# A change to a kernel

A Trainium2 kernel in raw Bass. Each change is traced through the code before it is run; then its result is given, and at the end why.

## The inputs

From the reference program:

~~~python
D_MODEL = 1024
BATCH = 1
SEQ = 256
DEPTH = 4
N_MIXERS = 3
HEAD_DIM = 64
N_HEADS = 12
MIX_WIDTH = N_HEADS * HEAD_DIM
N_MEM = 256
N_MEM_HEADS = 4
MEM_WIDTH = N_MEM_HEADS * HEAD_DIM
ROPE_DIM = HEAD_DIM // 4
ROPE_THETA = 500000.0
POS_OFFSET_RANGE = 8192
IDX_HEADS = 8
IDX_DIM = 64
TOPK_MAX = 256
QBLOCK_A = 64
DIL_PAIRS = ((128, 1), (512, 4), (2048, 16))
B_GROUP_HEADS = 4
B_V_DIM = MIX_WIDTH // B_GROUP_HEADS
MOBA_BLOCK = 256
MOBA_TOPK = 3
QBLOCK_C = 16
D_FF = -(-8 * D_MODEL // (3 * 256)) * 256
ALPHA = (2 * DEPTH) ** 0.25
BETA = (8 * DEPTH) ** -0.25
LN_EPS = 1e-5
WIDTH_A = 3 * MIX_WIDTH + IDX_HEADS * IDX_DIM + IDX_HEADS + IDX_DIM + MEM_WIDTH
WIDTH_BC = 3 * MIX_WIDTH + MEM_WIDTH
DEPTH_2 = 2
RW_HEADS = 8
RW_HEAD = 64
RW_DIM = RW_HEADS * RW_HEAD
RW_LORA_W = 64
RW_LORA_A = 64
RW_LORA_G = 128
RW_SPLITS = [RW_DIM, 2 * RW_DIM, 3 * RW_DIM, 3 * RW_DIM + RW_LORA_W,
             3 * RW_DIM + RW_LORA_W + RW_LORA_A]
SG_GROUPS = 4
SG_CHUNK = 128
def setup_inputs(seed=0):
    out = dict(first_inputs(seed))
    for name, value in second_inputs(seed + 1).items():
        if name != "x":
            out[name + "_2"] = value
    return out
def setup_inputs(seed=0):
    import zlib
    import numpy as np
    out = dict(_drawn_inputs(seed))
    spreads = {}
    factors = {'mem_ln_g': 8.0,
     'mem_ln_b': 5.239,
     'idx_kn_g': 6.04,
     'idx_kn_b': 8.0,
     'rw_w2_2': 8.0,
     'rw_a0_2': 2.786,
     'rw_k_k_2': 6.945,
     'rw_k_a_2': 4.851,
     'rw_gn_g_2': 8.0,
     'rw_gn_b_2': 8.0,
     'sg_ln_g_2': 8.0,
     'sg_ln_b_2': 8.0,
     'mla_q_norm_2': 8.0,
     'mla_kv_norm_2': 8.0,
     'moe_b_group_2': 8.0,
     'moe_b_expert_2': 8.0}
    for name, (base, spread) in spreads.items():
        noise = np.random.default_rng([zlib.crc32(name.encode()), seed]).standard_normal(out[name].shape)
        drawn = base * np.exp(spread * noise) if base else spread * noise
        out[name] = jnp.asarray(drawn.astype(out[name].dtype))
    for name, factor in factors.items():
        out[name] = (out[name] * factor).astype(out[name].dtype)
    return out
~~~

## The kernel

This version passes the check below. Parts that the changes do not touch are left out, as marked.

~~~python
import math
from contextlib import ExitStack, contextmanager
import numpy as np
import concourse.bass as bass
from concourse import mybir
ALU = mybir.AluOpType
ACT = mybir.ActivationFunctionType
AX = mybir.AxisListType
F32 = mybir.dt.float32
I32 = mybir.dt.int32
U32 = mybir.dt.uint32
P = 128
D = 1024
SEQ = 256
NT = SEQ // P
KD = D // P
MASKED = -1.0e30
TAKEN = -2.0e30
LN_EPS = 1e-5
DEPTH = 4
HEADS, DH = 12, 64
MIX = HEADS * DH
MEM_HEADS = 4
ROPE_HALF = DH // 8
ROPE_THETA = 500000.0
IDX_HEADS = 8
TOPK = SEQ // 4
WIDTH_A = 3 * MIX + IDX_HEADS * DH + IDX_HEADS + DH + MEM_HEADS * DH
WIDTH_BC = 3 * MIX + MEM_HEADS * DH
D_FF = -(-8 * D // (3 * 256)) * 256
ALPHA = (2 * DEPTH) ** 0.25
DILATIONS = (1, 4, 16)
DIL_WINDOW = 128
DEPTH_2 = 2
ALPHA_2 = (2 * DEPTH_2) ** 0.25
RW_HEADS, RW_DIM = 8, 512
RW_CHUNK = 64
RW_SHIFT = 3 * RW_DIM + 64 + 64 + 128
RW_GN_EPS = 64e-5
SG_GROUPS = 4
AB_IN = RW_SHIFT + 1024
MLA_HEADS = 16
MLA_IN = 256 + 256 + 32
RMS_EPS = 1e-6
XA_HEADS = 4
GROUPS, PER_GROUP = 4, 8
EXPERTS = GROUPS * PER_GROUP
MOE_FF = 512
PAIRS = EXPERTS // 2
PLACES = P // 2
COLUMNS = EXPERTS + 2
RING = 12
SLOT = 2048
FFN_UNITS = D_FF // (2 * P)
FFN_HELD = 3
FIRST_LAYERS = DEPTH
SECOND_LAYERS = DEPTH_2
ROOTS = NT * (1 + 2 * FIRST_LAYERS + len(range(0, FIRST_LAYERS, 3)) + 3 * SECOND_LAYERS
              + 3 * len(range(0, SECOND_LAYERS, 2)) + len(range(1, SECOND_LAYERS, 2)))
LAYER_NORMS = 1 + 2 * FIRST_LAYERS + 3 * SECOND_LAYERS
AB_GATE = (1792 + 512, 512)
AB_UNIT = (1792, 512)
AB_LORA = (1536, 256)
AB_KEYS, AB_QUERIES, AB_VALUES = (512, 512), (0, 512), (1024, 512)
AB_MIXED = (AB_LORA, AB_KEYS, AB_QUERIES, AB_VALUES)
CONST_PARTS = [("ident", P), ("causal", NT * SEQ), ("dilated", 3 * NT * SEQ), ("inv_freq", ROPE_HALF),
# ... lines 67 to 69 left out
CONST_AT = {}
for _name, _size in CONST_PARTS:
    CONST_AT[_name] = (sum(n for _, n in CONST_PARTS[:len(CONST_AT)]), _size)
CONST_WIDTH = sum(n for _, n in CONST_PARTS)
ROUTER_PARTS = ("numbers", "places", "one", "earlier", "all")
ROUTER_CONST = 640
def router_const(name):
    lo = ROUTER_CONST + CONST_AT[name][0] - CONST_AT["numbers"][0]
    return slice(lo, lo + CONST_AT[name][1])
def shape_constants():
    c = np.zeros((P, CONST_WIDTH), np.float32)
    def put(name, a):
        at, n = CONST_AT[name]
        c[:, at:at + n] = np.asarray(a, np.float32).reshape(P, n)
    p = np.arange(P)
    q = p[:, None, None] + P * np.arange(NT)[None, :, None]
    k = np.arange(SEQ)[None, None, :]
    put("ident", np.eye(P))
    put("causal", np.where(k <= q, 0.0, MASKED))
    put("dilated", np.stack([np.where((k <= q) & ((q - k) % r == 0) & (q - k <= r * DIL_WINDOW), 0.0, MASKED)
                             for r in DILATIONS], axis=1))
    put("inv_freq", np.tile(np.float32(ROPE_THETA) ** (-np.arange(ROPE_HALF, dtype=np.float32) / ROPE_HALF), (P, 1)))
# ... lines 92 to 103 left out
    put("numbers", np.tile(np.arange(EXPERTS), (P, 1)))
    put("places", np.tile(np.arange(PLACES), (P, 1)))
# ... lines 106 to 110 left out
    def __init__(self, sem, ahead=0):
        self.sem = sem
        self.n = -ahead
        self.turn = None
    def skip(self, k=1):
        self.n += k
    def next(self, k=1):
        self.n += k
        return self.value()
    def due(self):
        self.n += 1
        return self.turn is not None or self.n > 0
    def value(self):
        if self.turn is None:
            return self.n
        i, per = self.turn
        assert self.n > 0
        return i * per + self.n
@contextmanager
def rounds(eng, count, per):
    first = {t: t.n for t in per}
    with eng.Fori(0, count) as i:
        for t, k in per.items():
            t.turn = (i, k)
        yield i
        for t, k in per.items():
            assert t.n - first[t] == k, (t.sem, t.n - first[t], k)
            t.turn = None
            t.n = first[t] + k * count
def chunks_of(width):
    return [(c, min(512, width - c)) for c in range(0, width, 512)]
def build(nc, A, out):
    ctx = ExitStack()
    with ctx:
        def sem(name):
            return ctx.enter_context(nc.semaphore(name))
        def psum(name, banks):
            return ctx.enter_context(nc.psum_tensor(name, [P, banks, 512], F32))
        ring = ctx.enter_context(nc.sbuf_tensor("ring", [P, RING, SLOT], F32))
        x = ctx.enter_context(nc.sbuf_tensor("x", [P, NT, D], F32))
        ident = ctx.enter_context(nc.sbuf_tensor("ident", [P, P], F32))
        causal = ctx.enter_context(nc.sbuf_tensor("causal", [P, NT, SEQ], F32))
        small = ctx.enter_context(nc.sbuf_tensor("small", [P, 128], F32))
        ints = ctx.enter_context(nc.sbuf_tensor("ints", [P, 16 + SECOND_LAYERS], U32))
        roots = ctx.enter_context(nc.sbuf_tensor("roots", [P, 5, 8], F32))
        ARENA = 25056
        arena = ctx.enter_context(nc.sbuf_tensor("arena", [P, ARENA], F32))
        def at(offset, *dims):
            n = math.prod(dims)
            assert offset + n <= ARENA, (offset, dims)
            v = arena[:, offset:offset + n]
            if len(dims) == 1:
                return v
            names = "abcde"[:len(dims)]
            return v.rearrange(f"p ({' '.join(names)}) -> p {' '.join(names)}",
                               **dict(zip(names, dims)))
# ... lines 167 to 169 left out
        PROJ = 6144
# ... lines 171 to 173 left out
        QKT = PROJ + NT * WIDTH_A
# ... lines 175 to 177 left out
        ATT = QKT + 21 * SEQ + NT * 512
# ... lines 179 to 181 left out
        PT = at(ATT + 4096, 2, NT, SEQ)
        dsa_mask = at(ATT + 5120, NT, SEQ)
        dilated0 = dsa_mask
        idx_relu = at(ATT + 2048, 2, 2, SEQ)
        idx_score = at(ATT + 1024, NT, SEQ)
        ki2 = at(ATT, NT, 2, DH)
        rope_tmp = at(ATT + 3072, 4, 24 * ROPE_HALF)
        silu_g = at(PROJ, 2, SEQ)
        hT = at(PROJ + 512, 4, 2, SEQ)
        rest_hT = at(PROJ + 512, 4, SEQ)
        GATE = PROJ + 512 + 2048
        gates = at(GATE, NT, COLUMNS)
        logits36 = at(GATE + 80, NT, GROUPS + EXPERTS)
        picked = at(GATE + 160, NT, GROUPS, PER_GROUP)
        group_hot = at(GATE + 224, NT, GROUPS)
        group8 = at(GATE + 240, NT, 8)
        top8 = at(GATE + 256, NT, 8)
        router = at(GATE + 272, NT, 16)
        hot = at(GATE + 304, NT, EXPERTS)
        numbers = at(GATE + 368, EXPERTS)
        chosen = at(GATE + 400, NT, COLUMNS)
        place_of = at(GATE + 480, NT, COLUMNS)
        late_gates = at(GATE + 560, NT, EXPERTS)
        most = at(GATE + 624, 8)
        places = at(GATE + 640, PLACES)
        PAIR = GATE + 768
        rowsT = at(PAIR, KD, P)
        pair_silu = at(PAIR + 1024, MOE_FF)
        pair_h = at(PAIR + 1536, MOE_FF)
        pair_hT = at(PAIR + 2048, 4, P)
        spreadT = at(PAIR + 2560, NT, P)
        pair_y = at(PAIR + 2816, D)
        gathering = at(PAIR + 3840, NT, P)
        gated = at(PAIR + 4096, NT, P)
        moe_sum = at(2048, NT, D)
        p_ab = at(PROJ, NT, AB_IN)
        RW = PROJ + NT * AB_IN
        rwT = at(RW, 4, 4, P)
        rw_G = at(RW + 2048, RW_HEADS, 4 * P)
        shifted = [at(RW + 2048, NT, 256)] + [at(RW + 2560 + 1024 * n, NT, 512) for n in range(3)]
        rw_kk, rw_b, rw_g = [at(RW + 6144 + 1024 * n, NT, 512) for n in range(3)]
        rw_a, rw_tmp, rw_lw, rw_e, rw_pinv, rw_pexc = [at(RW + 9216 + 512 * n, 512) for n in range(6)]
        rw_square = at(RW + 9216 + 512 * 3, NT, 512)
        rw_WT = at(RW + 12288, 4, P)
        rw_state = at(RW + 12800, 4, 64)
        rw_decay = at(RW + 13056, NT, 4, 2)
        stat8 = at(RW + 13072, NT, 8)
        rw_bonus = at(RW + 13088, NT, 8)
        rw_zero = at(RW + 13104, P)
        rw_X = at(0, RW_HEADS, P)
        rw_XT = at(1024, RW_HEADS, P)
        rw_T1 = at(2048, RW_HEADS, P)
        rw_BT = at(3072, RW_HEADS, P)
        rw_Z, rw_Y0, rw_y = [at(4096 + 512 * n, 512) for n in range(3)]
        rw_SA = at(4096 + 1536, 2, 256)
        wmT = at(2048, SG_GROUPS, P)
        loraT = at(2560, NT, 2, P)
        sg_square = at(3072, 512)
        mla_q = at(PROJ, NT, MLA_HEADS, 96)
        mla_kv = at(PROJ + 3072, NT, MLA_HEADS, P)
        mlaT = at(PROJ + 7168, 21, SEQ)
        mlaT_more = at(0, 4, SEQ)
        mla_p = at(ATT, NT, MLA_IN)
        mla_qpe = at(ATT + 1088, NT, MLA_HEADS, 2, 32)
        mla_tmp = at(ATT + 3200, 4, 256)
        rope2 = at(ATT + 4480, 64)
        mla_kpe = at(ATT + 4224, NT, 4, 32)
        mla_qn = at(2048, NT, MLA_HEADS, 64)
        mla_kn = [at(1024, MLA_HEADS, 64), at(ATT + 5120, MLA_HEADS, 64)]
        latentT = at(2304, 4, SEQ)
        xa_v = at(PROJ, NT, D)
        xa_qT = at(PROJ + 2048, KD, SEQ)
        xa_kT = at(PROJ + 4096, KD, SEQ)
        root_in, root_out, root_power = roots[:, 0:2, :], roots[:, 2:4, :], roots[:, 4, :]
        rope_cos = small[:, 0:16].rearrange("p (t f) -> p t f", t=NT)
        rope_sin = small[:, 16:32].rearrange("p (t f) -> p t f", t=NT)
# ... lines 258 to 273 left out
        proj_done = sem("proj_done")
# ... lines 275 to 293 left out
        gm_full, gm_done = sem("gm_full"), sem("gm_done")
        vec_for_pe, vec_for_act = sem("vec_for_pe"), sem("vec_for_act")
        act_for_pe, act_for_vec = sem("act_for_pe"), sem("act_for_vec")
        pe_for_act, pe_for_vec = sem("pe_for_act"), sem("pe_for_vec")
# ... lines 298 to 306 left out
        def kind_of(layer):
            return layer % 3
        block = ctx.enter_context(nc.Block())
        @block.sync
        def _(sp):
            free = Tally(slots_used, ahead=RING)
            place = [0]
            def slot():
                if free.due():
                    sp.wait_ge(slots_used, free.value())
                s = place[0] % RING
                place[0] += 1
                return s
            def load(s, lo, hi, src):
                dst = ring[:, s, lo:hi]
                if len(src.shape) == 3:
                    dst = dst.rearrange("p (k n) -> p k n", k=src.shape[1])
                sp.dma_start(dst, src).then_inc(slot_full[s], 16)
            def load_chunk(w, c, n, per=4):
                K = w.shape[0]
                per = min(per, K // P)
                for k in range(0, K // P, per):
                    load(slot(), 0, per * n,
                         w[k * P:(k + per) * P, c:c + n].rearrange("(k p) n -> p k n", p=P))
            def load_linear(w):
                for c, n in chunks_of(w.shape[1]):
                    load_chunk(w, c, n)
            def rows(v):
                return v.partition_broadcast(P)
            def load_ln(g, b):
                s = slot()
                load(s, 0, D, rows(g))
                load(s, D, 2 * D, rows(b))
            def load_ffn(gate_up, down):
                def gate_and_up(u):
                    f = u * 2 * P
                    load(slot(), 0, SLOT, gate_up[:, f:f + 2 * P].rearrange("(k p) n -> p k n", p=P))
                    load(slot(), 0, SLOT, gate_up[:, f + D_FF:f + D_FF + 2 * P].rearrange("(k p) n -> p k n", p=P))
                def down_rows(u):
                    load(slot(), 0, SLOT, down[u * 2 * P:(u + 1) * 2 * P, :].rearrange("(k p) n -> p k n", p=P))
# ... lines 347 to 361 left out
                def pieces(e):
                    for name in ("moe_w_gate_2", "moe_w_up_2"):
                        for k in range(2):
                            yield A[name][layer, e, k * 512:(k + 1) * 512, :].rearrange("(k p) n -> p k n", p=P)
                    for f in range(2):
                        yield A["moe_w_down_2"][layer, e, f * 256:(f + 1) * 256, :].rearrange("(k p) n -> p k n", p=P)
# ... lines 368 to 384 left out
            def const(name):
                a, n = CONST_AT[name]
                return A["consts"][:, a:a + n]
# ... lines 388 to 469 left out
        def _(pe):
# ... lines 471 to 485 left out
            t_gm = Tally(gm_done, ahead=2)
            t_vec, t_act = Tally(vec_for_pe), Tally(act_for_pe)
            tr_items = [0]
            lin_items = [0]
            logit_items = [0]
            def slot(loads=1):
                s = place[0] % RING
                place[0] += 1
                pe.wait_ge(slot_full[s], full[s].next(16 * loads))
                return s
            def hold(loads):
                full[place[0] % RING].skip(16 * loads)
                place[0] += 1
            def mm(o, lhsT, rhs, start=True, stop=True):
                return nc.tensor.matmul(o, lhsT, rhs, start=start, stop=stop)
# ... lines 501 to 523 left out
            def even_lin():
                lin_items[0] += lin_items[0] % 2
# ... lines 526 to 597 left out
            def memory_columns():
                for t in range(NT):
                    pe.wait_ge(ln_done, t_ln.next())
                    for b in range(0, KD, 4):
                        transposes([memrows[:, t, (b + j) * P:(b + j + 1) * P] for j in range(4)], 1 if t == NT - 1 and b == 0 else 0)
            def x_columns(t, free_slots=0):
                pe.wait_ge(ln_done, t_ln.next())
                for b in range(0, KD, 4):
                    transposes([x[:, t, (b + j) * P:(b + j + 1) * P] for j in range(4)], free_slots if b == 0 else 0)
            def await_transposes():
                pe.wait_ge(tr_done, tr_items[0])
            def scores(parts):
                for o in parts:
                    b = logit_items[0] % 2
                    logit_items[0] += 1
                    if t_logit_free.due():
                        pe.wait_ge(logit_free, t_logit_free.value())
                    for t in range(NT):
                        for n, (qT, kT) in enumerate(o):
                            last = mm(sco[:, b, t * SEQ:(t + 1) * SEQ], qT[:, t * P:(t + 1) * P], kT,
                                      start=n == 0, stop=n == len(o) - 1)
                    last.then_inc(logit_full, 1)
            def attend(units):
                def values(h):
                    pe.wait_ge(pt_done, t_pt.next())
                    for blk, lo, width, v in units[h][1]:
                        if lo == 0:
                            if t_pv.due():
                                pe.wait_ge(pv_done, t_pv.value())
                        for k in range(NT):
                            last = mm(lin[lo:lo + width, blk % 2, 0:SEQ], v[k], PT[:, h % 2, k, :],
                                      start=k == 0, stop=k == NT - 1)
                        if lo + width == P:
                            last.then_inc(pv_full, 1)
# ... lines 632 to 646 left out
                def qk(qb, kb, odd):
                    r = slice(64 * odd, 64 * odd + 64)
                    return [(qkT[r, qb, :], qkT[r, kb, :])]
                def piece(j, v):
                    return (j // 2, 64 * (j % 2), 64, v)
# ... lines 652 to 680 left out
                def products(u, w, f, t):
                    for n in range(2):
                        last = mm(lin[:, 2 * t + n, :], hT[:, u % 4, f, t * P:(t + 1) * P], w[:, f, n * 512:(n + 1) * 512],
                                  start=u + f == 0, stop=u == FFN_UNITS - 1 and f == 1)
                    return last
                def down_rows():
                    return ring[:, slot(), :].rearrange("p (k n) -> p k n", k=2)
# ... lines 688 to 731 left out
            def mixer_ab():
                def held_chunk(n, per, t, w):
                    if t_proj.due():
                        pe.wait_ge(proj_done, t_proj.value())
                    lin_items[0] += 1
                    if not w:
                        w += [ring[:, slot(), 0:per * n].rearrange("p (k n) -> p k n", k=per) for _ in range(KD // per)]
                    for k in range(KD):
                        last = mm(lin[:, t, 0:n], xT[:, k, t * P:(t + 1) * P], w[k // per][:, k % per, :], start=k == 0, stop=k == KD - 1)
                    last.then_inc(lin_full, 1)
# ... lines 742 to 744 left out
                hold(5)
                pe.wait_ge(vec_for_pe, t_vec.next())
                transposes([ring[:, s, 1024 + g * P:1024 + (g + 1) * P] for g in range(SG_GROUPS)], 2)
                lora = slot(5)
# ... lines 749 to 756 left out
                await_transposes()
                pe.wait_ge(vec_for_pe, t_vec.next())
                for t in range(NT):
                    for g in range(SG_GROUPS):
# ... lines 761 to 765 left out
                def decay_and_rate(t):
                    mm(lin[:, 2, :], loraT[0:64, t, 0, :], ring[0:64, lora, 0:512])
                    return mm(lin[:, 3, :], loraT[64:128, t, 0, :], ring[64:128, lora, 0:512])
                decay_and_rate(0)
                pe.wait_ge(vec_for_pe, t_vec.next())
                for t in range(NT):
                    last = mm(sco[:, t, :], loraT[:, t, 1, :], ring[:, lora, 512:1024])
# ... lines 773 to 778 left out
                def decays(t, freed):
                    upto, strict = ring[:, const, P:2 * P], ring[:, const, 0:P]
                    ins = mm(lin[:, 3, :], upto, rw_lw)
                    if freed:
                        ins.then_inc(slots_used, freed)
                    mm(lin[:, 2, :], strict, rw_lw)
                    for pair in range(4):
                        last = mm(sco[:, t, 2 * pair:2 * pair + 2], rw_lw[:, pair * P:(pair + 1) * P], ring[:, const, 10 * P:10 * P + 2])
                    last.then_inc(pe_for_act, 1)
                pe.wait_ge(slot_full[const], full_const.n + 16)
                pe.wait_ge(vec_for_pe, t_vec.next())
                decays(0, 1)
                held_chunk(512, 4, 1, w)
                pe.wait_ge(exps_done, 1)
                decay_and_rate(1).then_inc(pe_for_vec, 1)
                held_chunk(512, 4, 0, values)
                pe.wait_ge(vec_for_pe, t_vec.next(2))
                decays(1, 0)
                held_chunk(512, 4, 1, values)
                hold(1)
                hold(2)
                for t in range(NT):
                    for pair in range(4):
                        c = slice(pair * P, (pair + 1) * P)
                        transposes([rw_kk[:, t, c], p_ab[:, t, c], rw_b[:, t, c], p_ab[:, t, 512 + pair * P:512 + (pair + 1) * P]])
                    await_transposes()
                    if t == 1:
                        pe.wait_ge(y_read, t)
                    for h in range(RW_HEADS):
                        r = slice(64 * (h % 2), 64 * (h % 2) + 64)
                        if t_gm.due():
                            pe.wait_ge(gm_done, t_gm.value())
                        queries = rwT[r, h // 2, 0:2, :].rearrange("p a b -> p (a b)")
                        mm(sco[:, h % 2, 0:2 * P], rwT[r, h // 2, 2, :], queries)
                        mm(sco[:, h % 2, 2 * P:4 * P], rwT[r, h // 2, 3, :], queries).then_inc(gm_full, 1)
                    pe.wait_ge(gm_done, t_gm.n + 2)
                    v = p_ab[:, t, 1024:1536]
                    for h in range(RW_HEADS):
                        c = slice(64 * h, 64 * h + 64)
                        mm(lin[:, 2, c], rw_G[:, h, 2 * P:3 * P], v[:, c])
                    for h in range(RW_HEADS):
                        c = slice(64 * h, 64 * h + 64)
                        last = mm(lin[:, 3, c], rw_G[:, h, 3 * P:4 * P], v[:, c])
                    last.then_inc(pe_for_act, 1)
                    if t == 0:
                        t_vec.skip(1)
                    for level in range(6):
                        for g in range(2):
                            pe.wait_ge(vec_for_pe, t_vec.next())
                            for h in range(4 * g, 4 * g + 4):
                                last = mm(lin[:, g, h % 4 * P:(h % 4 + 1) * P], rw_BT[:, h, :], rw_X[:, h, :])
                                if t + level + h == 0:
                                    last.then_inc(slots_used, 10)
                            last.then_inc(pe_for_act, 1)
                        for g in range(2):
                            pe.wait_ge(act_for_pe, t_act.next())
                            for h in range(4 * g, 4 * g + 4):
                                last = mm(lin[:, 2 + g, h % 4 * P:(h % 4 + 1) * P], rw_T1[:, h, :], rw_XT[:, h, :])
                            if level < 5:
                                for h in range(4 * g, 4 * g + 4):
                                    last = mm(sco[:, g, h % 4 * P:(h % 4 + 1) * P], rw_XT[:, h, :], rw_T1[:, h, :])
                            last.then_inc(pe_for_vec, 1)
                    pe.wait_ge(vec_for_pe, t_vec.next())
                    for h in range(RW_HEADS):
                        last = mm(lin[64 * (h % 2):64 * (h % 2) + 64, 0, h // 2 * P:(h // 2 + 1) * P], rw_kk[:, t, 64 * h:64 * h + 64], rw_XT[:, h, :])
                    last.then_inc(pe_for_act, 1)
                    zero, finite = rw_zero[0:1, :], ring[0:1, const, 0:256]
                    for o in range(2):
                        mm(lin[:, 2 + o, 0:256], zero, finite, stop=False)
                    for h in range(RW_HEADS):
                        mm(lin[:, 2 + h % 2, h // 2 * 64:h // 2 * 64 + 64], rw_XT[:, h, :], rw_Z[:, 64 * h:64 * h + 64], start=False, stop=False)
                    pe.wait_ge(act_for_pe, t_act.next())
                    for half in range(2):
                        rs = slice(64 * half, 64 * half + 64)
                        head_rows = [slice(64 * (h % 2), 64 * (h % 2) + 64) for h in range(RW_HEADS)]
                        pe.wait_ge(vec_for_pe, t_vec.next())
                        for h in range(RW_HEADS):
                            last = mm(lin[rs, 2 + h % 2, h // 2 * 64:h // 2 * 64 + 64], rw_WT[head_rows[h], h // 2, rs], rw_state[head_rows[h], h // 2, :],
                                      start=False, stop=h >= RW_HEADS - 2)
                        last.then_inc(pe_for_act, 1)
                        mm(lin[:, 0, 0:256], zero, finite, stop=False)
                        for h in range(RW_HEADS):
# ... lines 861 to 879 left out
                def last_rows():
                    pe.wait_ge(ya_done, 2)
                    transposes([p_ab[:, 1, b * P:(b + 1) * P] for b in range(4)], 2)
                    await_transposes()
                pe.wait_ge(y_read, NT)
                output_linear(mixT, 0, last_rows)
            def mla():
                linear_by_tile(xT, D, MLA_IN, lambda: x_columns(1, 1))
                hold(3)
                pe.wait_ge(vec_for_pe, t_vec.next())
                for b0 in range(0, 4, 2):
                    transposes([mla_p[:, t, (b0 + b) * P:(b0 + b + 1) * P] for b in range(2) for t in range(NT)], 1 if b0 == 0 else 0)
                await_transposes()
                linear(latentT[:, 0:2, :], 256, MLA_HEADS * 96)
                linear(latentT[:, 2:4, :], 256, MLA_HEADS * P)
                pe.wait_ge(vec_for_pe, t_vec.next())
                q_src = lambda t, b: mla_qn[:, t, 2 * b:2 * b + 2, :].rearrange("p h d -> p (h d)")
                k_src = lambda t, b: mla_kn[t][:, 2 * b:2 * b + 2, :].rearrange("p h d -> p (h d)")
# ... lines 898 to 914 left out
            def memory_attention(free_slots):
                even_lin()
                linear_columns(memT, 2, lambda: x_columns(1, free_slots))
                linear(memT, D, D)
                await_transposes()
                linear_columns(xT, 2)
                pe.wait_ge(proj_done, t_proj.n + 2)
                attend([([[(xa_qT[:, 2 * h + b, :], xa_kT[:, 2 * h + b, :]) for b in range(2)]],
                         [(2 * h + b, 0, P, [xa_v[:, k, 256 * h + P * b:256 * h + P * b + P] for k in range(NT)]) for b in range(2)])
                        for h in range(XA_HEADS)])
                pe.wait_ge(pv_done, t_pv.n + 2)
                output_linear(mixT)
            def moe(layer):
# ... lines 928 to 938 left out
                last.then_inc(pe_for_vec, 1)
                pe.wait_ge(vec_for_pe, t_vec.next())
                earlier, every = ring[:, s, router_const("earlier")], ring[:, s, router_const("all")]
                mm(sco[:, 1, 0:COLUMNS], earlier, chosen[:, 0, :])
# ... lines 943 to 950 left out
                def gather():
                    pe.wait_ge(selected, t_selected.next())
                    for half in range(2):
                        for j in range(4):
                            b = 4 * half + j
                            for t in range(NT):
                                last = mm(trp[:, banks[half], j * P:(j + 1) * P], x[:, t, b * P:(b + 1) * P], gathering[:, t, :],
                                          start=t == 0, stop=t == NT - 1)
                        last.then_inc(tr_full, 1)
                def combine():
                    pe.wait_ge(pair_out, t_out.next())
                    for t in range(NT):
                        for n in range(2):
                            last = mm(lin[:, 2 * (1 - t) + n, :], spreadT[:, t, :], pair_y[:, n * 512:(n + 1) * 512])
                        last.then_inc(combined, 1)
# ... lines 966 to 1115 left out
        def _(act):
# ... lines 1117 to 1119 left out
            t_gu, t_h = Tally(gu_full), Tally(h_done, ahead=2)
            t_vec, t_pe = Tally(vec_for_act), Tally(pe_for_act)
            t_lin = Tally(lin_full)
            tr_items = [0]
            lin_items = [0]
            proj_items = [0]
            def even_lin():
                lin_items[0] += lin_items[0] % 2
            def evacuate_linear(K, N, dst):
                for lo, n in chunks_of(N):
                    act.wait_ge(slots_used, used.next(max(1, K // 512)))
                    pair = 2 * (lin_items[0] % 2)
                    lin_items[0] += 1
                    proj_items[0] += 1
                    nc.scalar.activation(dst[:, :, lo:lo + n], lin[:, pair:pair + 2, 0:n],
                                         ACT.Copy).then_inc(proj_done, 1)
            def evacuate_transposes(dst, rows=P):
                b = tr_items[0] % 2
                tr_items[0] += 1
                act.wait_ge(tr_full, t_tr.next())
                shape = dst.shape
                n = shape[1] * shape[2]
                nc.scalar.activation(dst, trp[0:rows, b, 0:n].rearrange("p (a b) -> p a b", a=shape[1]),
                                     ACT.Copy).then_inc(tr_done, 1)
            def tile_columns(dstT, t):
                for b in range(0, KD, 4):
                    evacuate_transposes(dstT[:, b:b + 4, t * P:(t + 1) * P])
            def columns(dstT):
                for t in range(NT):
                    tile_columns(dstT, t)
            def attend(n_units, groups, blocks_after, first_block):
                S = S1 if groups == 1 else S3
                def exps(h):
                    act.wait_ge(smax_done, t_smax.next())
                    for t in range(NT):
                        s = S[:, h % 2, t, :, :].rearrange("p g k -> p (g k)")
                        last = nc.scalar.activation(s, s, ACT.Exp, bias=negmax[:, h % 2, t:t + 1],
                                                    accum_out=rowsum[:, h % 2, t:t + 1])
                    last.then_inc(exp_done, 1)
                blocks = [first_block]
                def outputs(h):
                    while blocks[0] < blocks_after(h):
                        act.wait_ge(pv_full, t_pv.next())
                        nc.scalar.activation(mixT[:, blocks[0], :], lin[:, blocks[0] % 2, 0:SEQ], ACT.Copy).then_inc(pv_done, 1)
                        blocks[0] += 1
# ... lines 1165 to 1187 left out
            def mixer_ab():
# ... lines 1189 to 1196 left out
                def held_chunk(which, t):
                    lo, n = AB_MIXED[which]
                    act.wait_ge(lin_full, t_lin.next())
                    lin_items[0] += 1
                    proj_items[0] += 1
                    nc.scalar.activation(p_ab[:, t, lo:lo + n], lin[:, t, 0:n], ACT.Copy).then_inc(proj_done, 1)
                def shift(which):
                    lo, n = AB_MIXED[which]
                    dst = shifted[which]
                    act.wait_ge(proj_done, proj_items[0])
                    act.dma_start(dst[16:P, :, :], p_ab[15:P - 1, :, lo:lo + n]).then_inc(shift_loaded[which], 16)
                    act.dma_start(dst[1:16, :, :], p_ab[0:15, :, lo:lo + n]).then_inc(shift_loaded[which], 16)
                    act.dma_start(dst[0:1, 1, :], p_ab[P - 1:P, 0, lo:lo + n]).then_inc(shift_loaded[which], 16)
                held_chunk(0, 0)
                held_chunk(0, 1)
                shift(0)
                act.wait_ge(vec_for_act, t_vec.next())
                nc.scalar.activation(p_ab[:, :, 1536:1600], p_ab[:, :, 1536:1600], ACT.Tanh)
                nc.scalar.activation(p_ab[:, :, 1664:1792], p_ab[:, :, 1664:1792], ACT.Sigmoid).then_inc(act_for_pe, 1)
# ... lines 1216 to 1219 left out
                def sigmoids():
                    act.wait_ge(vec_for_act, t_vec.next())
                    nc.scalar.activation(rw_tmp, rw_tmp, ACT.Sigmoid)
                    nc.scalar.activation(rw_a, rw_a, ACT.Sigmoid).then_inc(act_for_vec, 1)
                def exponents(t):
                    act.wait_ge(pe_for_act, t_pe.next())
                    nc.scalar.activation(rw_e, lin[:, 3, :], ACT.Exp)
                    nc.scalar.activation(rw_pinv, lin[:, 3, :], ACT.Exp, scale=-1.0)
                    nc.scalar.activation(rw_pexc, lin[:, 2, :], ACT.Exp).then_inc(exps_done, 1)
                    nc.scalar.activation(rw_decay[:, t, :, :].rearrange("p a b -> p (a b)"), sco[:, t, 0:8], ACT.Exp).then_inc(act_for_vec, 1)
# ... lines 1230 to 1277 left out
                def evacuate_columns(dst):
                    for c in range(2):
                        act.wait_ge(slots_used, used.next(2))
                        pair = 2 * (lin_items[0] % 2)
                        lin_items[0] += 1
                        proj_items[0] += 1
                        nc.scalar.activation(dst[:, 4 * c:4 * c + 4, :].rearrange("p a b -> p (a b)"),
                                             lin[:, pair:pair + 2, :].rearrange("p a b -> p (a b)"), ACT.Copy).then_inc(proj_done, 1)
# ... lines 1286 to 1290 left out
            def moe(layer):
                used.skip(1)
                act.wait_ge(vec_for_act, t_vec.next())
                for t in range(NT):
                    nc.scalar.activation(hot[:, t, 0:GROUPS], logits36[:, t, 0:GROUPS], ACT.Exp, bias=router[:, t, 8:9],
# ... lines 1296 to 1299 left out
                def gathered():
                    for half in range(2):
                        act.wait_ge(tr_full, t_tr.next())
                        nc.scalar.activation(rowsT[:, 4 * half:4 * half + 4, :].rearrange("p a b -> p (a b)"), trp[:, banks[half], :],
                                             ACT.Copy).then_inc(tr_done, 1)
# ... lines 1305 to 1326 left out
            for layer in range(FIRST_LAYERS):
# ... lines 1328 to 1331 left out
                if layer == 0:
                    used.skip(1)
                    columns(memT)
                    act.wait_ge(vec_for_act, t_vec.next())
                    nc.scalar.activation(small[:, 0:32], small[:, 96:128], ACT.Sin).then_inc(act_for_vec, 1)
                    evacuate_linear(D, 512, mkv)
# ... lines 1338 to 1384 left out
        def _(pool):
            asked = Tally(root_asked)
            nc.gpsimd.memset(root_in, 1.0)
            nc.gpsimd.memset(root_power, -0.5).then_inc(pool_step, 1)
            pool.wait_ge(pool_step, 1)
            with rounds(pool, ROOTS // 2, {asked: 2}):
                for b in range(2):
                    pool.wait_ge(root_asked, asked.next())
                    nc.gpsimd.tensor_tensor(root_out[:, b, :], root_in[:, b, :], root_power, ALU.pow).then_inc(root_done, 1)
        @block.vector
        def _(dve):
# ... lines 1396 to 1409 left out
            root_items = [0]
            shifts = [0]
            V = nc.vector
            ring_fill = [0] * RING
            place = [0]
            def passed(n, loads=1):
                for _ in range(n):
                    ring_fill[place[0] % RING] += 16 * loads
                    place[0] += 1
                used.skip(n)
            def own_slot(loads):
                s = place[0] % RING
                passed(1, loads)
                dve.wait_ge(slot_full[s], ring_fill[s])
                return s
            def ask_root(v, op, c):
                b, n = root_items[0] % 2, v.shape[1]
                root_items[0] += 1
                V.tensor_scalar(root_in[:, b, 0:n], v, c, None, op).then_inc(root_asked, 1)
                return root_out[:, b, 0:n]
            def rsqrt(v, op, c):
                answer = ask_root(v, op, c)
                dve.wait_ge(root_done, t_root.next())
                return answer
# ... lines 1434 to 1447 left out
            def add_and_normalise(alpha):
                complete = used.n
                s = own_slot(2)
                for t in range(NT):
                    if t == 0:
                        dve.wait_ge(pe_for_vec, t_pe.next())
                    else:
                        dve.wait_ge(slots_used, complete)
                    V.scalar_tensor_tensor(x[:, t, :], x[:, t, :], alpha, lin[:, 2 * t:2 * t + 2, :].rearrange("p a b -> p (a b)"),
                                           ALU.mult, ALU.add).then_inc(y_taken, 1)
                    dve.wait_ge(y_taken, t_taken.next())
                    normalise(x, t, s)
# ... lines 1460 to 1472 left out
            def attend(n_units, groups, mask_of, scale):
                S = S1 if groups == 1 else S3
# ... lines 1475 to 1530 left out
            def ffn():
                for u in range(FFN_UNITS):
                    for f in range(2):
                        dve.wait_ge(silu_done, t_silu.next())
                        V.tensor_tensor(hT[:, u % 4, f, :], silu_g[:, f, :], sco[:, f, SEQ:2 * SEQ], ALU.mult).then_inc(h_done, 1)
            def spread(v, n):
                return v.unsqueeze(2).to_broadcast([P, v.shape[1], n])
# ... lines 1538 to 1554 left out
            def mixer_ab():
                def settle(ins):
                    ins.then_inc(dve_step, 1)
                    dve.wait_ge(dve_step, t_step.next())
                def later_slot(loads):
                    s = place[0] % RING
                    passed(1, loads)
                    return s, ring_fill[s]
                for which in range(len(AB_MIXED)):
                    V.memset(shifted[which][0:1, 0, :], 0.0)
                V.memset(rw_zero[0:1, :], 0.0)
                settle(V.memset(rw_state, 0.0))
# ... lines 1567 to 1580 left out
                ws = groups(ring[:, sg, 1024:1536])
                V.tensor_tensor(ws, ws, ring[:, sg, 1540:1540 + P].unsqueeze(1).to_broadcast([P, SG_GROUPS, P]), ALU.mult).then_inc(vec_for_pe, 1)
                dve.wait_ge(proj_done, t_proj.next())
                for t in range(NT):
# ... lines 1585 to 1588 left out
                    if t == 0:
                        settle(ins)
                ins.then_inc(vec_for_pe, 1)
                def mixed(which):
                    lo, n = AB_MIXED[which]
                    ps, before = p_ab[:, :, lo:lo + n], shifted[which]
                    dve.wait_ge(shift_loaded[which], 48 * (1 + shifts[0]))
                    settle(V.tensor_tensor(before, before, ps, ALU.subtract))
                    settle(V.tensor_tensor(before, before, tiles(ring[:, mu, lo:lo + n]), ALU.mult))
                    return V.tensor_tensor(ps, ps, before, ALU.add)
                dve.wait_ge(slot_full[mu], mu_filled)
                mixed(0).then_inc(vec_for_act, 1)
                dve.wait_ge(proj_done, t_proj.next())
                t_proj.skip(8)
                dve.wait_ge(pe_for_vec, t_pe.next())
                for t in range(NT):
                    for g in range(SG_GROUPS):
                        c = slice(P * g, P * g + P)
                        last = V.scalar_tensor_tensor(groups(p_ab[:, t, 2304:2816])[:, g, :], sco[:, t, c], ring[:, sg, 1536 + g:1537 + g],
                                                      p_ab[:, t, 1792 + P * g:1792 + P * g + P], ALU.add, ALU.mult)
                last.then_inc(vec_for_pe, 1)
                settle(mixed(1))
                dve.wait_ge(slot_full[p0], p0_filled)
                keys = p_ab[:, :, 512:1024]
                settle(V.tensor_tensor(rw_kk, keys, tiles(k_k), ALU.mult))
                settle(V.tensor_tensor(rw_square, rw_kk, rw_kk, ALU.mult))
                settle(V.tensor_reduce(stat8.rearrange("p t h -> p (t h)"), rw_square.rearrange("p t (h d) -> p (t h) d", h=RW_HEADS), AX.X, ALU.add))
                for t in range(NT):
                    settle(V.tensor_tensor(heads(rw_kk[:, t, :]), heads(rw_kk[:, t, :]), spread(rsqrt(stat8[:, t, :], ALU.max, 1e-24), 64), ALU.mult))
                dve.wait_ge(slot_full[lora], lora_filled)
                def rates(t):
                    r, k = [p_ab[:, t, 512 * n:512 * n + 512] for n in range(2)]
                    dve.wait_ge(pe_for_vec, t_pe.next())
                    V.tensor_tensor(rw_tmp, lin[:, 2, :], w0, ALU.add)
                    V.tensor_tensor(rw_a, lin[:, 3, :], a0, ALU.add).then_inc(vec_for_act, 1)
                    if t == 0:
                        V.tensor_copy(rw_g, sco[:, :, :])
                    dve.wait_ge(act_for_vec, t_act.next())
                    V.tensor_scalar(rw_lw, rw_tmp, -math.exp(-0.5), None, ALU.mult).then_inc(vec_for_pe, 1)
                    V.tensor_tensor(rw_b[:, t, :], rw_kk[:, t, :], rw_a, ALU.mult)
                    settle(V.scalar_tensor_tensor(shifted[1][:, 0, :], rw_a, 1.0, k_a, ALU.subtract, ALU.mult))
                    settle(V.scalar_tensor_tensor(k, shifted[1][:, 0, :], 1.0, k, ALU.add, ALU.mult))
                    if t == 0:
                        settle(mixed(2))
                    else:
                        settle(mixed(3))
                    settle(V.tensor_tensor(rw_tmp, r, k, ALU.mult))
                    settle(V.tensor_tensor(rw_tmp, rw_tmp, r_k, ALU.mult))
                    settle(V.tensor_reduce(rw_bonus[:, t, :], heads(rw_tmp), AX.X, ALU.add))
                    dve.wait_ge(act_for_vec, t_act.next())
                    V.tensor_tensor(rw_kk[:, t, :], rw_kk[:, t, :], rw_pexc, ALU.mult)
                    V.tensor_tensor(r, rw_e, r, ALU.mult)
                    V.tensor_tensor(rw_b[:, t, :], rw_b[:, t, :], rw_pinv, ALU.mult)
                    V.tensor_tensor(k, k, rw_pinv, ALU.mult).then_inc(vec_for_pe, 1)
                for t in range(NT):
                    rates(t)
                shifts[0] += 1
                dve.wait_ge(slot_full[const], const_filled)
                dve.wait_ge(slot_full[gn], gn_filled)
                def finish(t):
                    y = heads(rw_y)
                    v = p_ab[:, t, 1024:1536]
                    s = stat8[:, 0, :]
                    settle(V.tensor_reduce(s, y, AX.X, ALU.add))
                    yield
                    settle(V.tensor_scalar(s, s, 1.0 / 64, None, ALU.mult))
                    settle(V.tensor_tensor(y, y, spread(s, 64), ALU.subtract))
                    yield
                    settle(V.tensor_tensor(rw_pexc, rw_y, rw_y, ALU.mult))
                    yield
                    settle(V.tensor_reduce(s, heads(rw_pexc), AX.X, ALU.add))
                    yield
                    settle(V.tensor_scalar(s, s, 1.0 / 64, None, ALU.mult))
                    answer = ask_root(s, ALU.add, RW_GN_EPS)
                    settle(V.tensor_tensor(heads(rw_tmp), heads(v), spread(rw_bonus[:, t, :], 64), ALU.mult))
                    yield
                    settle(V.tensor_tensor(rw_tmp, rw_tmp, gn_b, ALU.add))
                    yield
                    dve.wait_ge(root_done, t_root.next())
                    settle(V.tensor_tensor(y, y, spread(answer, 64), ALU.mult))
                    yield
                    settle(V.tensor_tensor(rw_y, rw_y, gn_g, ALU.mult))
                    yield
                    settle(V.tensor_tensor(rw_y, rw_y, rw_tmp, ALU.add))
                    yield
                    V.tensor_tensor(p_ab[:, t, 0:512], rw_y, rw_g[:, t, :], ALU.mult).then_inc(ya_done, 1)
                flat = lambda v, g: v[:, 4 * g:4 * g + 4, :].rearrange("p h k -> p (h k)")
                rest = iter(())
                for t in range(NT):
                    eye = ident[:, :].unsqueeze(1).to_broadcast([P, RW_HEADS, P])
                    V.tensor_copy(rw_X, eye)
                    V.tensor_copy(rw_XT, eye)
                    for h in range(RW_HEADS):
                        dve.wait_ge(gm_full, t_gm.next())
                        V.tensor_tensor(rw_G[:, h, :], sco[:, h % 2, :], ring[:, const, 0:4 * P], ALU.mult).then_inc(gm_done, 1)
                        t_gm_done.skip(1)
                    dve.wait_ge(gm_done, t_gm_done.n)
                    for level in range(7):
                        for g in range(2):
                            if level:
                                dve.wait_ge(pe_for_vec, t_pe.next())
                                ins = V.tensor_tensor(flat(rw_XT, g), flat(rw_XT, g), lin[:, 2 + g, :], ALU.subtract)
                            if 0 < level < 6:
                                V.tensor_tensor(flat(rw_X, g), flat(rw_X, g), sco[:, g, :], ALU.subtract)
                            if level < 6:
                                mask = ring[:, const, (4 + level) * P:(5 + level) * P].unsqueeze(1).to_broadcast([P, 4, P])
                                ins = V.tensor_tensor(rw_BT[:, 4 * g:4 * g + 4, :], rw_G[:, 4 * g:4 * g + 4, 0:P], mask, ALU.mult)
                            if level < 6 or g == 1:
                                ins.then_inc(vec_for_pe, 1)
                            next(rest, None)
                    for _ in rest:
                        pass
                    V.memset(stat8[:, 1, 0:1], 0.0).then_inc(vec_for_pe, 1)
                    for half in range(2):
                        dve.wait_ge(pe_for_vec, t_pe.next())
                        if t + half < 2:
                            settle(V.tensor_tensor(rw_state, rw_state, lin[:, 0, 0:256].rearrange("p (a d) -> p a d", a=4), ALU.add))
                            ins = V.tensor_tensor(rw_state, rw_state, rw_decay[:, t, :, half].unsqueeze(2).to_broadcast([P, 4, 64]), ALU.mult)
                            if half == 0:
                                ins.then_inc(vec_for_pe, 1)
                            else:
                                settle(ins)
                    dve.wait_ge(pe_for_vec, t_pe.next())
                    pairs = lambda a: a.rearrange("p (h o d) -> p h o d", o=2, d=64)
                    settle(V.tensor_tensor(rw_y, lin[:, 1, :], rw_Y0, ALU.add))
                    for o in range(2):
                        ins = V.tensor_tensor(pairs(rw_y)[:, :, o, :], pairs(rw_y)[:, :, o, :], sco[:, o, 0:256].rearrange("p (h d) -> p h d", d=64), ALU.add)
                    ins.then_inc(y_read, 1)
                    dve.wait_ge(y_read, t + 1)
                    rest = finish(t)
                for _ in rest:
                    pass
            def mla():
                V.memset(mla_qpe, 0.0)
# ... lines 1723 to 1728 left out
                for t in range(NT):
# ... lines 1730 to 1744 left out
                    if t == NT - 1:
                        ins.then_inc(vec_for_pe, 1)
                    else:
                        ins.then_inc(dve_step, 1)
# ... lines 1749 to 1751 left out
                for t in range(NT):
# ... lines 1753 to 1758 left out
                    if t == NT - 1:
                        ins.then_inc(vec_for_pe, 1)
                    else:
                        ins.then_inc(dve_step, 1)
                        dve.wait_ge(dve_step, t_step.next())
                attend(MLA_HEADS, 1, lambda g: causal[:, :, :], 96 ** -0.5)
            def route():
# ... lines 1766 to 1825 left out
                for t in tiles:
                    ins = V.scalar_tensor_tensor(chosen[:, t, 0:EXPERTS], numbers, router[:, t, 1:2], chosen[:, t, 0:EXPERTS], ALU.is_equal, ALU.add)
                ins.then_inc(vec_for_pe, 1)
                dve.wait_ge(act_for_vec, t_act.next())
                e2, total, norm, first, second = [router[:, :, c:c + 1] for c in (11, 9, 12, 13, 14)]
# ... lines 1831 to 1855 left out
            def check_overflow(layer):
                V.tensor_scalar(ints[0:1, 16 + layer:17 + layer], most[0:1, 0:1], float(PLACES), None, ALU.is_gt).then_inc(overflow_known, 1)
            def moe(layer):
                route()
                def select(first):
                    for dst, weight in ((gathering, chosen), (gated, gates)):
                        for t in range(NT):
                            for j in range(2):
                                column = bass.ds(first + j, 1)
                                ins = V.tensor_scalar(dst[:, t, PLACES * j:PLACES * j + PLACES], places, place_of[:, t, column],
                                                      weight[:, t, column], ALU.is_equal, ALU.mult)
                    ins.then_inc(selected, 1)
                def add_combined():
                    for t in range(NT):
                        dve.wait_ge(combined, t_combined.next())
                        dve.wait_ge(y_added, t_y.next())
                        V.tensor_tensor(moe_sum[:, t, :], moe_sum[:, t, :], lin[:, 2 * (1 - t):2 * (1 - t) + 2, :].rearrange("p a b -> p (a b)"),
                                        ALU.add).then_inc(y_added, 1)
# ... lines 1874 to 1922 left out
            ROUND = 1.5 * 2.0 ** 23
            TURN = (6.28125, 0.0019340515136718750, 1.2556659146180184e-06)
# ... lines 1925 to 2011 left out
_INS = ["x", "mem", "positions", "mem_ln_g", "mem_ln_b", "w_in_a", "idx_kn_g", "idx_kn_b", "w_in_b", "w_in_c", "w_mem_kv",
# ... lines 2013 to 2018 left out
def kernel(**inputs):
# ... lines 2020 to 2023 left out
    for name in _INS + ["consts"]:
# ... lines 2025 to 2030 left out
        args[name] = nc.dram_tensor(f"in_{name}", a.shape, mybir.dt.from_np(a.dtype), kind="ExternalInput").ap()
    o = nc.dram_tensor("out_0", (1, SEQ, D), F32, kind="ExternalOutput").ap()
# ... lines 2033 to 2036 left out
~~~

## The check

Each version is built for the chip and then run in the instruction-level simulator with its race detector on. The run must end, and the outputs must be finite and agree with the reference within bounds. A version can fail by a data race, a semaphore race, a deadlock, NaN or inf, wrong values, a read of memory that it has not written, or a refusal by the build. The simulator fills memory that was never written with NaN and refuses most reads of bytes that still belong to an earlier tile. The race detector takes semaphore waits and drains, with what follows from them, as order. Queue order serves between TensorE's matmuls and transposes, except in the row-tile case below; on another engine it does not order a compute instruction's write after an earlier compute instruction's read, whatever the distance. It also counts as data races, when nothing orders them, two engines on one PSUM bank and 32-partition quadrant, reads included; two matmuls from different row tiles of one tiling mode into one bank and quadrant; and two Pool instructions in which different Q7 cores both read or both write the same 16 partitions, the cores being counted from each operand's start partition. A wait on an engine's compute instruction covers its earlier compute instructions. Most reads of SBUF or PSUM bytes last written under another tensor's name are refused, padding included.

## Change 1, to the kernel above

~~~diff
--- before.py
+++ after.py
@@ -218,7 +218,7 @@
         RW = PROJ + NT * AB_IN
         rwT = at(RW, 4, 4, P)
         rw_G = at(RW + 2048, RW_HEADS, 4 * P)
-        shifted = [at(RW + 2048, NT, 256)] + [at(RW + 2560 + 1024 * n, NT, 512) for n in range(3)]
+        shifted = [at(RW + 2048, NT, 256)] + [at(RW + 2560 + 1024 * n, NT, 512) for n in range(2)] + [at(4096, NT, 512)]
         rw_kk, rw_b, rw_g = [at(RW + 6144 + 1024 * n, NT, 512) for n in range(3)]
         rw_a, rw_tmp, rw_lw, rw_e, rw_pinv, rw_pexc = [at(RW + 9216 + 512 * n, 512) for n in range(6)]
         rw_square = at(RW + 9216 + 512 * 3, NT, 512)
@@ -812,6 +812,8 @@
                         mm(sco[:, h % 2, 0:2 * P], rwT[r, h // 2, 2, :], queries)
                         mm(sco[:, h % 2, 2 * P:4 * P], rwT[r, h // 2, 3, :], queries).then_inc(gm_full, 1)
                     pe.wait_ge(gm_done, t_gm.n + 2)
+                    if t == 0:
+                        pe.wait_ge(vec_for_pe, t_vec.next(2))
                     v = p_ab[:, t, 1024:1536]
                     for h in range(RW_HEADS):
                         c = slice(64 * h, 64 * h + 64)
@@ -820,8 +822,6 @@
                         c = slice(64 * h, 64 * h + 64)
                         last = mm(lin[:, 3, c], rw_G[:, h, 3 * P:4 * P], v[:, c])
                     last.then_inc(pe_for_act, 1)
-                    if t == 0:
-                        t_vec.skip(1)
                     for level in range(6):
                         for g in range(2):
                             pe.wait_ge(vec_for_pe, t_vec.next())
@@ -1630,8 +1630,6 @@
                     settle(V.scalar_tensor_tensor(k, shifted[1][:, 0, :], 1.0, k, ALU.add, ALU.mult))
                     if t == 0:
                         settle(mixed(2))
-                    else:
-                        settle(mixed(3))
                     settle(V.tensor_tensor(rw_tmp, r, k, ALU.mult))
                     settle(V.tensor_tensor(rw_tmp, rw_tmp, r_k, ALU.mult))
                     settle(V.tensor_reduce(rw_bonus[:, t, :], heads(rw_tmp), AX.X, ALU.add))
@@ -1642,7 +1640,6 @@
                     V.tensor_tensor(k, k, rw_pinv, ALU.mult).then_inc(vec_for_pe, 1)
                 for t in range(NT):
                     rates(t)
-                shifts[0] += 1
                 dve.wait_ge(slot_full[const], const_filled)
                 dve.wait_ge(slot_full[gn], gn_filled)
                 def finish(t):
@@ -1683,6 +1680,9 @@
                         V.tensor_tensor(rw_G[:, h, :], sco[:, h % 2, :], ring[:, const, 0:4 * P], ALU.mult).then_inc(gm_done, 1)
                         t_gm_done.skip(1)
                     dve.wait_ge(gm_done, t_gm_done.n)
+                    if t == 0:
+                        mixed(3).then_inc(vec_for_pe, 1)
+                        shifts[0] += 1
                     for level in range(7):
                         for g in range(2):
                             if level:
~~~

### Trace

1. The diff, hunk by hunk.
 - `shifted[3]` moves from RW+4608..5632 to arena 4096..5120. `shifted[0..2]` stay.
 - On PE at t == 0, `t_vec.next(2)` with a wait goes before the `lin[:, 2]`/`lin[:, 3]` products, and `t_vec.skip(1)` goes away.
 - On DVE, `mixed(3)` and its wait on `shift_loaded[3]` leave `rates(1)`.
 - `shifts[0] += 1` moves.
 - `mixed(3).then_inc(vec_for_pe, 1)` is added after the eight `gm_full` products of t == 0.

2. Do the `vec_for_pe` counts still match? Let the count be c after the `rw_lw` increment of `rates(1)`. PE's earlier `next(2)` takes it to c. DVE then gives c+1 (end of `rates(1)`), c+2 (`mixed(3)`) and c+3 (level 0, g 0). PE now waits for c+2, and its first level waits for c+3. The old version skipped c+1 and waited for c+2 at level 0. Later levels and t = 1 stay one higher on both sides, so the counts agree.

3. Does the shift count hold? `mixed(3)` waits for `48 * (1 + shifts[0])` with `shifts[0]` still 0, which is three DMAs of 16. The increment of `shifts` follows it. That closes.

4. What lies at 4096..5120? `rw_Z` is 4096..4608 and `rw_Y0` is 4608..5120. Their producers are the `lin[:, 2]` and `lin[:, 3]` products, which now come after PE's wait for c+2. The final add of `mixed(3)` carries that increment, and the wait covers the earlier DVE reads. ScalarE's evacuation is partly left out, but the `last.then_inc(pe_for_act, 1)` it needs comes after that wait. The alias closes there.

5. Would the old place have clashed? `rw_G` is RW+2048..6144, and the `gm_full` products write it before `mixed(3)`. The new place avoids that. `shifted[1]`, scratch in `rates`, is finished by then.

6. Are `mu` and the values still right when read late? `ring[:, mu, ...]` is read by `mixed(3)`. The printed release `last.then_inc(slots_used, 10)` is at t + level + h == 0, behind c+3, and no printed release lies between. The transposes read `rw_kk`, `rw_b` and columns 0..1024 of `p_ab`; values, columns 1024..1536, are first read by PE after c+2. Both close.

7. What did the removed wait order besides the shift? ScalarE's `shift` runs `act.wait_ge(proj_done, proj_items[0])` before its DMAs, and `proj_done` comes from `held_chunk`, which waits for `lin_full`. So DVE's old wait on `shift_loaded[3]` implied that PE's `held_chunk(512, 4, 1, values)` had finished reading `xT[:, k, t * P:(t + 1) * P]`, t = 1.

8. Which DVE wait implies that now, before the loop? PE's order is `decays(1, 0)`, whose last matmul increments `pe_for_act`, and then `held_chunk(512, 4, 1, values)`. `exponents(1)` waits for that `pe_for_act` and increments `act_for_vec`; this is the last engine wait in `rates(1)`. It covers `decays(1, 0)` and earlier PE work, not the eight matmuls that follow. `slot_full[const]` and `slot_full[gn]` concern loads. Next come `V.tensor_copy(rw_X, eye)` and `V.tensor_copy(rw_XT, eye)`, which write arena 0..1024 and 1024..2048. The first `gm_full` wait comes only after both copies.

9. Does `xT` lie there? Its line is left out. It holds KD * SEQ = 2048 words. `wmT` and `loraT` (2048..3072) and `sg_square` (up to 3584) lie in the middle block and are used around the chunks, so a live `xT` does not fit there. Among the 2048-word blocks below PROJ, 0..2048 fits. At 4096..6144 the new `V.memset(shifted[3][0:1, 0, :], 0.0)` would itself hit `xT`. At 0..2048, DVE may overwrite `xT` while PE still streams k = 0..7 for t = 1.

10. Could ScalarE's queue close it? That needs `held_chunk(3, 1)` before `exponents(1)`, and those lines are left out. PE issues `decays(1, 0)` first, so the matching ScalarE order puts `exponents(1)` first. In that order `act_for_vec` says nothing about the later chunk. TensorE and VectorE are independent engines ordered only by semaphores, as the Trainium skill's architecture page states.

11. Is there a hang? `mixed(3)` needs only `shift(3)`, which the old `rates(1)` needed even earlier. PE's c+2 needs the gm products, which PE has already issued. No cycle appears.

12. Weighing: counts, aliases, slot lifetime and value order close. What remains is the write of `rw_X`/`rw_XT` over `xT`, whose order came only through the moved wait. The race detector is expected to report PE's `xT` read against DVE's copy. Doubt remains only from the unseen address of `xT` and ScalarE's unseen order.

Verdict before the run: it fails with a data race (chance of passing: 14 in 100).

### Result

The version failed with a data race.

~~~text
RaceCondition: Single-core race (core 0)
WRITE(arena) without proper synchronization with prior op READ(arena) which is PE instruction #3279, but this WRITE is only synchronized with PE instructions through #3278.
Prior Instruction I-4990 :  PE Matmult wait:S[proj_done]>=36 out=[dt.float32@lin_set+512:[[2048, 128], [1, 512]]] in=[dt.float32@ring_set+2048:[[24576, 128], [1, 512]], dt.float32@arena_set+128:[[25056, 128], [1, 128]]] start_tensor_calc=True stop_tensor_calc=False tile_size=(128, 128) tile_position=(0, 0) 
Current Instruction I-10524 : DVE TensorCopy wait:S[slot_full4]>=400 out=[dt.float32@arena_set:[[25056, 128], [1, 1024]]] in=[dt.float32@ident_set:[[128, 128], [0, 8], [1, 128]]] 
~~~

## Trying a fix

Steps 7 to 9 found this fault. PE instruction #3279 is the first `xT` matmul of the t = 1 values chunk, reading `arena_set+128`; DVE's I-10524 is `V.tensor_copy(rw_X, eye)` over arena 0..1024. Its ordering reaches only PE #3278, the end of `decays(1, 0)`.

~~~diff
--- before.py
+++ after.py
@@ -1674,6 +1674,4 @@
                 for t in range(NT):
                     eye = ident[:, :].unsqueeze(1).to_broadcast([P, RW_HEADS, P])
-                    V.tensor_copy(rw_X, eye)
-                    V.tensor_copy(rw_XT, eye)
                     for h in range(RW_HEADS):
                         dve.wait_ge(gm_full, t_gm.next())
@@ -1681,4 +1679,6 @@
                         t_gm_done.skip(1)
                     dve.wait_ge(gm_done, t_gm_done.n)
+                    V.tensor_copy(rw_X, eye)
+                    V.tensor_copy(rw_XT, eye)
                     if t == 0:
                         mixed(3).then_inc(vec_for_pe, 1)
~~~

Both copies now follow the `gm_full` waits, whose PE increments come after every `xT` read of `held_chunk(512, 4, 1, values)`. They still precede the level 0 increments that PE awaits before reading `rw_X` and `rw_XT`, and no semaphore count changes. Level 1 updates them only after `pe_for_vec`. The late `mixed(3)` stays. What remains is a fault hidden behind the first, most likely over an unseen use of arena 4096..5120. Chance of passing: 85 in 100.

The patched version passed the check.

The pass confirms that placing both copies behind the `gm_full` waits closes the reported race, in the simulator; the patched version was not run on a chip. The patch cures the fault and keeps the whole change. It also orders the copies after the `gm_full` products at t = 1, where this race does not arise. The first `gm_full` wait would already suffice. The printed lines show no second place to mend.

## Why change 1 failed

The deciding rule, from the Trainium skill's architecture page, is that engines run in parallel and only semaphores order them. In the passing kernel `mixed(3)` stood in `rates(1)`, so its `shift_loaded[3]` wait came before both copies and protected them through `proj_done` and `lin_full`. A chip could overwrite `xT` before PE reads it; no chip run shows how often.

The trace in hindsight. The forecast before the first run was right. Steps 7 and 8 decided it, and they hold. Step 9 inferred the address of `xT` because its line is left out; the message's offset for k = 0, t = 1 settles it at 0. Step 10 inferred ScalarE's unprinted order, and the message's bound agrees with it. The pass of the patched version, which keeps the new place of `shifted[3]` and the shifted `vec_for_pe` counts, supports steps 2, 4 and 6 in the simulator.

To carry over. When a change moves a wait later on one engine, list every read and write between its old and new place, and check which of them relied on that wait, directly or through other engines, to follow an earlier access of the same bytes.
